# A change to a kernel

A Trainium2 kernel in raw Bass. Each change is traced through the code before it is run; then its result is given, and at the end why.

## The inputs

From the reference program:

~~~python
D_MODEL = 2048
BATCH = 1
SEQ = 256
DEPTH = 2
DEC_BATCH = 1
DEC_SEQ = 64
PAST_LEN = 256
CHUNK = 64
N_A = (DEPTH + 1) // 2
N_C = DEPTH // 2
EPS = 1e-6
RET_HEADS = 8
RET_DK = 128
RET_DV = 128
RET_WIDTH = RET_HEADS * RET_DV
POOL_WINDOWS = (2, 4, 8, 16)
POOL_GROUPS = 4
POOL_WIDTH = D_MODEL // 2
POOL_GROUP_DIM = POOL_WIDTH // POOL_GROUPS
POOL_BUF = max(POOL_WINDOWS) - 1
IN_A = 2 * RET_HEADS * RET_DK + 2 * RET_WIDTH + POOL_WIDTH
ML_HEADS = 8
ML_DK = 128
ML_DV = 256
ML_QK = ML_HEADS * ML_DK
ML_V = ML_HEADS * ML_DV
ML_CONV = 4
IN_C = 2 * ML_QK + 2 * ML_V + 2 * ML_HEADS
D_FF = 5632
FFN_CONV = 3
kernel_name = 'streaming_retention_pool_mlstm_convffn'
_drawn_inputs = setup_inputs
def setup_inputs(seed: int = 0) -> dict:
    key = jax.random.key(seed)
    ks = iter(jax.random.split(key, 40))
    nrm = lambda shape, scale: scale * jax.random.normal(next(ks), shape, jnp.float32)
    return {
        'x_prompt': nrm((BATCH, SEQ, D_MODEL), 1.0),
        'x_sample': nrm((DEC_BATCH, DEC_SEQ, D_MODEL), 1.0),
        'state_ret': nrm((N_A, DEC_BATCH, RET_HEADS, RET_DK, RET_DV), 0.3),
        'cache_pool': nrm((N_A, DEC_BATCH, POOL_BUF, POOL_WIDTH), 1.0),
        'state_mlstm_C': nrm((N_C, DEC_BATCH, ML_HEADS, ML_DK, ML_DV), 0.3),
        'state_mlstm_n': nrm((N_C, DEC_BATCH, ML_HEADS, ML_DK), 0.3),
        'state_mlstm_m': nrm((N_C, DEC_BATCH, ML_HEADS), 1.0),
        'cache_mlstm_conv': nrm((N_C, DEC_BATCH, ML_CONV - 1, 2 * ML_QK), 1.0),
        'cache_ffn_conv': nrm((DEPTH, DEC_BATCH, FFN_CONV - 1, D_FF), 1.0),
        'norm_mix': 1.0 + nrm((DEPTH, D_MODEL), 0.02),
        'norm_ffn': 1.0 + nrm((DEPTH, D_MODEL), 0.02),
        'norm_final': 1.0 + nrm((D_MODEL,), 0.02),
        'w_in_a': nrm((N_A, D_MODEL, IN_A), D_MODEL ** -0.5),
        'w_pool': nrm((N_A, POOL_GROUPS, POOL_GROUP_DIM, POOL_GROUP_DIM), POOL_GROUP_DIM ** -0.5),
        'pool_scale': 1.0 + nrm((N_A, POOL_WIDTH), 0.1),
        'w_out_a': nrm((N_A, RET_WIDTH + POOL_WIDTH, D_MODEL), (RET_WIDTH + POOL_WIDTH) ** -0.5),
        'w_in_c': nrm((N_C, D_MODEL, IN_C), D_MODEL ** -0.5),
        'conv_c_w': nrm((N_C, ML_CONV, 2 * ML_QK), 0.5),
        'conv_c_b': nrm((N_C, 2 * ML_QK), 0.01),
        'b_i': nrm((N_C, ML_HEADS), 0.1),
        'b_f': jnp.linspace(3.0, 6.0, ML_HEADS, dtype=jnp.float32)[None, :] + nrm((N_C, ML_HEADS), 0.1),
        'ml_norm': 1.0 + nrm((N_C, ML_V), 0.02),
        'w_out_c': nrm((N_C, ML_V, D_MODEL), ML_V ** -0.5),
        'w_up': nrm((DEPTH, D_MODEL, D_FF), D_MODEL ** -0.5),
        'w_gate': nrm((DEPTH, D_MODEL, D_FF), D_MODEL ** -0.5),
        'ffn_conv_w': nrm((DEPTH, FFN_CONV, D_FF), 0.6),
        'ffn_conv_b': nrm((DEPTH, D_FF), 0.01),
        'w_down': nrm((DEPTH, D_FF, D_MODEL), D_FF ** -0.5),
    }
def setup_inputs(seed=0):
    import zlib
    import numpy as np
    out = dict(_drawn_inputs(seed))
    spreads = {}
    factors = {'norm_final': 2.91, 'ml_norm': 7.11, 'ffn_conv_b': 7.157}
    for name, (base, spread) in spreads.items():
        noise = np.random.default_rng([zlib.crc32(name.encode()), seed]).standard_normal(out[name].shape)
        drawn = base * np.exp(spread * noise) if base else spread * noise
        out[name] = __import__('jax').numpy.asarray(drawn.astype(out[name].dtype))
    for name, factor in factors.items():
        out[name] = (out[name] * factor).astype(out[name].dtype)
    return out
~~~

## The kernel

This version passes the check below. Parts that the changes do not touch are left out, as marked.

~~~python
from contextlib import ExitStack, contextmanager
import numpy as np
import concourse.bass as bass
from concourse import mybir
F32 = mybir.dt.float32
F32R = mybir.dt.float32r
ALU = mybir.AluOpType
ACT = mybir.ActivationFunctionType
P = 128
D_MODEL, SEQ, DEC_SEQ, PAST_LEN = 2048, 256, 64, 256
T = SEQ + DEC_SEQ
HEADS, DK = 8, 128
# ... lines 13 to 16 left out
KT = D_MODEL // P
# ... lines 18 to 20 left out
UK, UM = 4, 2
UW = UK * UM * P
WIDE_LO = 512 - T
AHEAD = RING - 1
U_HEADS = 0
U_POOL = U_HEADS + HEADS * 8
U_OUTA = U_POOL + POOL_GROUPS * 4
U_FFN0 = U_OUTA + KT // UM * 4
FFN_UNITS = FT // UM * 8 + KT // UM * FT // UK
U_ML = U_FFN0 + FFN_UNITS
U_GATES = U_ML + 4
GATE_UNITS = 2
U_OUTC = U_ML + GATE_UNITS + HEADS * 12
U_FFN1 = U_OUTC + KT // UM * 4
UNITS = U_FFN1 + FFN_UNITS
# ... lines 36 to 38 left out
PR_FFN0 = PR_OUTA + KT // UM
FFN_PAIRS = FT + len(BLOCKS) * KT // UM
FFN_GROUPS = FFN_PAIRS // 2
OUT_GROUPS = KT // UM // 2
PR_ML = PR_FFN0 + FFN_PAIRS
PR_OUTC = PR_ML + HEADS * 3
PR_FFN1 = PR_OUTC + KT // UM
# ... lines 46 to 48 left out
        self.at, self.width = {}, 0
    def add(self, name, width):
        self.at[name] = (self.width, width)
# ... lines 52 to 66 left out
class Count:
    def __init__(self, sem):
        self.sem, self.base, self.n, self.i, self.per = sem, 0, 0, None, 0
    def inc(self, ins):
        ins.then_inc(self.sem, 1)
        self.n += 1
# ... lines 73 to 87 left out
class Unit:
    def __init__(self, first, i=None, per=0):
        assert per % RING == 0
        self.first, self.i, self.per = first, i, per
        self.slot = first % RING
    def plus(self, k):
        return Unit(self.first + k, self.i, self.per)
    def number(self, add=0):
        return self.first + add if self.i is None else self.i * self.per + (self.first + add)
    def turn(self, scale, add):
        known = self.first // RING * scale + add
        return known if self.i is None else self.i * (self.per // RING * scale) + known
    @property
    def exists(self):
        return self.first < UNITS
def trunk_kernel(nc, x_in, weights, w_pool_in, cols_in, consts_in, ret_tables_in, ret_state_in, ml_state_in,
                 y_out, ret_out, pool_out, c_out, m_out, conv_out, ffn_out, m_scratch):
    with ExitStack() as ctx:
# ... lines 106 to 115 left out
        rt = sb("rt", T)
        sq_sum, sq_one = sb("sq_sum", T), sb("sq_one", T)
        std = sb("std", T)
# ... lines 119 to 121 left out
        used = [0]
        HALF = T // 2
        def piece(width, restart=False):
            if restart:
                used[0] = 0
            at = used[0]
            used[0] += width
            assert used[0] <= WORK, used
# ... lines 130 to 135 left out
        heads_only = used[0]
        first_sq = work[:, heads_only + 6 * T:heads_only + 6 * T + 16 * T]
        q_t, k_pad = piece(T), piece(3 * P)
        k_blocks_at = used[0]
# ... lines 140 to 147 left out
        v_blocks_at = used[0]
# ... lines 149 to 181 left out
        low_both = piece(4 * T)
        low_gate, low_up = low_both[:, 0:2 * T], low_both[:, 2 * T:4 * T]
        left, left_t = piece(4 * P), piece(4 * P)
# ... lines 185 to 192 stand in the diff
            return work[:, at:at + 3 * P].rearrange("p (n s a) -> p n s a", n=3, s=4)
        k_blocks, v_blocks = token_blocks(k_blocks_at), token_blocks(v_blocks_at)
        def turned_block(turned, s, f):
# ... lines 196 to 198 left out
        def two(ap, width=T):
            return ap.rearrange("p (m t) -> p m t", m=2)
        def tile(ap, t):
            return ap[:, bass.ds(t * T, T)]
        def tiles(ap, t):
            return ap[:, bass.ds(t * T, 2 * T)]
# ... lines 205 to 208 left out
        def highs(ap, t):
            return two(ap[:, bass.ds(t * 2 * T, 4 * T)], 2 * T)[:, :, 0:T]
        def lows(ap, t):
            return two(ap[:, bass.ds(t * 2 * T, 4 * T)], 2 * T)[:, :, T:2 * T]
# ... lines 213 to 215 left out
        eps, eps4 = con[:, CON["eps"]:CON["eps"] + 1], con[:, CON["eps4"]:CON["eps4"] + 1]
        late = con[:, CON["late"]:CON["late"] + SEQ]
        def blocks(ap, width):
# ... lines 219 to 224 stand in the diff
            return gb[:, 2 * b:2 * b + 2, 0:T]
        def lows_of(b):
            return gb[:, 2 * b:2 * b + 2, T:T + WIDE_LO]
        left_bank = ab[:, 1, :].rearrange("p (u c) -> p u c", u=2)
        def both(ap):
            return ap.unsqueeze(1).to_broadcast([P, 2, T])
        def sems(text):
            return [sem(name) for name in text.split()]
# ... lines 233 to 235 left out
        zeros_ready, first_a_hi, first_w_hi, first_a, first_w = sems(
            "zeros_ready first_a_hi first_w_hi first_a first_w")
        mix_loaded, cols_loaded, con_loaded, w_pool_loaded, ret_table_loaded, ret_s0_loaded, c_loaded = sems(
            "mix_loaded cols_loaded con_loaded w_pool_loaded ret_table_loaded ret_s0_loaded c_loaded")
        ret_stored, c_stored, y_stored, rows_stored = sems("ret_stored c_stored y_stored rows_stored")
        hi_ready, lo_ready, unit_used, pair_taken = sems("hi_ready lo_ready unit_used pair_taken")
        a_hi_ready, a_ready, sq_done, pool_step = sems("a_hi_ready a_ready sq_done pool_step")
        norm_sum, norm_std, rt_ready = sems("norm_sum norm_std rt_ready")
        first_squares, first_sum, last_added, last_squares, z_ready, rt_half = sems(
            "first_squares first_sum last_added last_squares z_ready rt_half")
        dve_step, = sems("dve_step")
        qk_raw, qk_ready, ret_intra, v_tok_ready, ret_state, mix_ready = sems(
            "qk_raw qk_ready ret_intra v_tok_ready ret_state mix_ready")
        ret_scores, ret_summed, ret_sq_sum = sems("ret_scores ret_summed ret_sq_sum")
        v_turned, v_tok_act, k_turned, k_tok_ready, k_tok_act, gate_ready = sems(
            "v_turned v_tok_act k_turned k_tok_ready k_tok_act gate_ready")
        gate_tanh, ret_sq, ret_std, mix_hi = sems("gate_tanh ret_sq ret_std mix_hi")
        b_ready, = sems("b_ready")
        pooled_ready, pool_summed, pool_hi = sems("pooled_ready pool_summed pool_hi")
        conv_ready, up_ready, f_ready, gelu_ready, up_hi = sems("conv_ready up_ready f_ready gelu_ready up_hi")
        gates_dve, gates_act, gates_turned, gates_tok = sems(
            "gates_dve gates_act gates_turned gates_tok")
        rows_in_dram, m_loaded = sems("rows_in_dram m_loaded")
        qk_conv, qk_tanh_ready, qk_silu, late_ready, iw_ready, dw_ready, ml_intra, vm_tok_ready = sems(
            "qk_conv qk_tanh_ready qk_silu late_ready iw_ready dw_ready ml_intra vm_tok_ready")
        ml_scores, vm_turned, ml_summed, num_sq_ready, ml_state, ml_var, ml_std, ml_rs = sems(
# ... lines 262 to 268 stand in the diff
            out, f = [], 0
            for k in BLOCKS:
                down_unit, down_pair = unit0 + 4 * k, pair0 + k
                out.append((f, k, unit0, pair0, down_unit, down_pair))
                unit0, pair0, f = down_unit + KT // UM * (k // UK), down_pair + KT // UM, f + k
# ... lines 274 to 276 left out
        def _(sp):
            def load(u):
                if u.i is not None or u.first >= RING:
# ... lines 280 to 283 left out
            def loads(first, count):
                with sp.Fori(0, count // RING) as i:
                    for j in range(RING):
                        load(Unit(first + j, i, RING))
            def head_row(array, h):
                return array[bass.ds(h, 1)].rearrange("o p n -> p (o n)")
            def load_x(n, first, count):
                q = slice(first * T, (first + count) * T)
                sp.dma_start(x[:, q], x_in[:, q]).then_inc(x_loaded[n], 16)
            for k in range(UK):
                part = slice(k * UM * P, (k + 1) * UM * P)
# ... lines 295 to 322 left out
            first = U_HEADS + HEADS * 8 + 8
            loads(first, 8)
            sp.wait_ge(ret_state, HEADS)
            sp.dma_start(ret_out[HEADS - 1], s_new).then_inc(ret_stored, 16)
            loads(first + 8, U_FFN0 + 32 - first - 8)
# ... lines 328 to 333 left out
            def load_m(h):
                sp.dma_start(m_b, m_scratch[bass.ds(h, 1)].to_broadcast([P, TP])).then_inc(m_loaded, 16)
# ... lines 336 to 354 left out
            sp.wait_ge(ml_state, HEADS)
            sp.dma_start(c_out[HEADS - 1], c_new).then_inc(c_stored, 16)
            sp.dma_start(conv_out, conv_rows).then_inc(rows_stored, 16)
            sp.dma_start(m_out, g_m[0:HEADS, 0:2]).then_inc(rows_stored, 16)
# ... lines 359 to 374 stand in the diff
            def add_square(t, sem_, at):
                pool.wait_ge(pool_step, step.value())
                pool.wait_ge(sem_, at)
                pool.wait_ge(cols_loaded, 16)
                step.inc(nc.gpsimd.tensor_tensor(sq_one[:], tile(x, t), tile(x, t), ALU.mult))
                pool.wait_ge(pool_step, step.value())
                step.inc(nc.gpsimd.tensor_tensor(sq_sum[:], sq_sum[:], sq_one[:], ALU.add))
            def squares(norm, pair, pairs=KT // 2):
                if norm > 1:
                    pool.wait_ge(norm_sum, norm)
                step.inc(nc.gpsimd.memset(sq_sum[:], 0.0))
# ... lines 386 to 389 left out
                nc.gpsimd.tensor_copy(sq_one[:, 0:1], sq_sum[:, 0:1]).then_inc(sq_done, 1)
            squares(1, PR_OUTA)
            squares(2, PR_ML - KT // 2)
            squares(3, PR_OUTC)
# ... lines 394 to 402 stand in the diff
                pe.wait_ge(lo_ready, u.number(1))
                if kg == 0 and taken is not None:
                    pe.wait_ge(pair_taken, taken)
                for m in range(outs):
                    for k in range(UK):
                        at = u.slot * UW + (k * outs + m) * P
                        hi, lo = high(act, kg * UK + k), low(act, kg * UK + k)
                        for n, (w, v) in enumerate(((w_hi, hi), (w_hi, lo), (w_lo, hi))):
                            last = nc.tensor.matmul(bank(b, m), w[:, at:at + P], v,
                                                    start=kg == k == n == 0,
                                                    stop=kg == groups - 1 and k == UK - 1 and n == 2)
                last.then_inc(unit_used, 1)
            def left_of(u, q, quads, act, out):
                for k in range(UK):
                    t = (q * UK + k) * 2 * T + T + WIDE_LO
# ... lines 418 to 421 left out
            def wide_quad(u, q, quads, act, taken, group, apart=False, fresh=None, out=left_bank):
# ... lines 423 to 429 left out
                def next_left():
                    if final:
                        return
                    if fresh is not None:
                        pe.wait_ge(fresh[0], fresh[1] + fresh[2] * (q + 2))
                    pe.wait_ge(hi_ready, u.number(4))
# ... lines 436 to 464 stand in the diff
                        low_weights(p)
                late = fresh is not None and q == quads - 2
                high_weights(0)
                if not late:
                    next_left()
                high_weights(1)
                if late:
                    next_left()
                if not low_first:
                    for p in range(2):
                        low_weights(p)
# ... lines 476 to 530 left out
            def warm_up():
                pe.wait_ge(zeros_ready, 1)
                for n in range(3):
                    small(ab[:, 1, 0:T], std[:, 0:P], std[:])
            def first_unit():
                for k in range(UK):
# ... lines 537 to 544 left out
                    for m in range(UM):
                        at, hi, lo = (k * UM + m) * P, high(a, k), low(a, k)
                        for n, (w, v) in enumerate(((w_hi, hi), (w_hi, lo), (w_lo, hi))):
                            last = nc.tensor.matmul(bank(0, m), w[:, at:at + P], v,
                                                    start=k == n == 0, stop=False)
                last.then_inc(unit_used, 1)
# ... lines 551 to 590 left out
            def ffn(unit0, pair0, k_norm, a_base, f_base, group, last=False):
                for n, (f, k, u0, p0, down_u, down_p) in enumerate(ffn_blocks(unit0, pair0)):
# ... lines 593 to 619 left out
            def gate_unit(g):
                u = Unit(U_GATES + g)
                pe.wait_ge(lo_ready, u.number(1))
                for k in range(2 * UK):
                    at, kk = u.slot * UW + k * P, g * 2 * UK + k
                    for n, v in enumerate((high(a, kk), low(a, kk))):
# ... lines 626 to 628 left out
                last.then_inc(unit_used, 1)
# ... lines 630 to 634 left out
            def ml_scores_of(h):
# ... lines 636 to 638 left out
                for n, at in enumerate((0, P, s)):
# ... lines 640 to 726 left out
        def _(act):
            def split(u):
# ... lines 729 to 731 left out
                if u.i is not None or u.first >= RING:
                    act.wait_ge(unit_used, u.number(1 - RING))
                at = u.slot * UW
                nc.scalar.activation(w_hi[:, at:at + UW], raw[:, at:at + UW], ACT.Copy).then_inc(hi_ready, 1)
            def a_upper(p, weight, sem_, at):
                act.wait_ge(sem_, at)
                act.wait_ge(mix_loaded if weight == "mix0" else cols_loaded, 16)
                for m in range(2):
                    last = nc.scalar.activation(high(a, p * 2 + m), tile(x, p * 2 + m), ACT.Copy,
                                                scale=col(weight, p * 2, m))
                last.then_inc(a_hi_ready, 1)
            def norm(k):
                act.wait_ge(norm_sum, k + 1)
                nc.scalar.activation(std[:], ab[:, 0, 0:T], ACT.Sqrt, scale=1.0 / D_MODEL, bias=eps)\
# ... lines 746 to 749 left out
            def ret_place_v(h):
                act.wait_ge(v_turned, h + 1)
                for s in (0, 2):
                    for f in range(4):
                        last = nc.scalar.activation(token_rows(v_tok, s, f), turned_block(v_blocks, s, f), ACT.Copy)
                last.then_inc(v_tok_act, 1)
            def ret_place_k(h):
                act.wait_ge(k_turned, h + 1)
                for s in (0, 2):
                    for f in range(4):
                        last = nc.scalar.activation(token_rows(k_tok, s, f), turned_block(k_blocks, s, f), ACT.Copy)
                last.then_inc(k_tok_act, 1)
            def ret_squares(h):
                act.wait_ge(ret_summed, h + 1)
                nc.scalar.activation(mix, ab[:, 3, 0:T], ACT.Copy)
# ... lines 765 to 769 left out
            def ret_mix(h):
                act.wait_ge(mix_ready, h + 1)
                act.wait_ge(cols_loaded, 16)
                nc.scalar.activation(high(b, h), mix, ACT.Copy).then_inc(mix_hi, 1)
# ... lines 774 to 783 left out
            def pool_upper(j):
                act.wait_ge(pool_summed, j + 1)
                for m in range(2):
                    last = nc.scalar.activation(high(b, HEADS + 2 * j + m), ab[:, 2 + m, 0:T], ACT.Copy,
                                                scale=col("pool_scale", 0, 2 * (POOL_GROUPS - 1 - j) + m))
                last.then_inc(pool_hi, 1)
            def first_part(k):
                act.wait_ge(x_loaded[min(k, 2)], 16)
                nc.scalar.activation(high(a, k), tile(x, k), ACT.Copy, scale=col("mix0", k))\
                    .then_inc(a_hi_ready if k % 2 else first_a_hi, 1)
                at = slice(k * UM * P, (k + 1) * UM * P)
                act.wait_ge(first_raw[k] if k < UK - 1 else raw_loaded[0], 16)
                nc.scalar.activation(w_hi[:, at], raw[:, at], ACT.Copy)\
                    .then_inc(first_w_hi if k < UK - 1 else hi_ready, 1)
            act.dma_start(cols[:, 0:KT], cols_in[:, 0:KT]).then_inc(mix_loaded, 16)
            for n, (first, count) in enumerate(((0, 1), (1, 1), (2, 2))):
                at = slice(first * T, (first + count) * T)
# ... lines 801 to 844 left out
            def place_left(group, half):
                act.wait_ge(left_turned, group + 1)
                if half == 0:
                    act.wait_ge(left_added, group)
                for tokens in (2 * half, 2 * half + 1):
                    for feats in range(4):
                        last = nc.scalar.activation(left_t_blocks[feats * 32:(feats + 1) * 32, :, tokens, :],
                                                    left_blocks[tokens * 32:(tokens + 1) * 32, :, feats, :], ACT.Copy)
                last.then_inc(left_placed, 1)
            def out_groups(unit0, pair0, weight, extra, group):
# ... lines 855 to 867 left out
                a_upper(KT // UM - 2, weight, pair_taken, pair0 + KT // UM - 1)
# ... lines 869 to 872 left out
            def ffn_gelu(g):
                act.wait_ge(conv_ready, g + 1)
                nc.scalar.activation(g_act, g_conv, ACT.Gelu_apprx_tanh).then_inc(gelu_ready, 1)
            def ffn_upper(g, t):
# ... lines 877 to 887 stand in the diff
                    for j in range(8):
                        split(Unit(u0 + AHEAD + j))
                        if j == 1 and n == 0:
                            a_upper(KT // UM - 1, weight, pair_taken, p0)
# ... lines 892 to 920 left out
                    else:
                        for m in range(1, 4):
                            for j in range(2 * quads):
                                split(Unit(down_u + AHEAD + 2 * quads * m + j))
                                if j in (1, 2):
# ... lines 926 to 928 left out
                                    else:
                                        act.wait_ge(pair_taken, down_p + done + 1)
                                        z_of(done)
# ... lines 932 to 934 left out
                if next_weight:
                    a_upper(KT // UM - 2, next_weight, pair_taken, down_p + KT // UM - 1)
                else:
                    act.wait_ge(pair_taken, down_p + KT // UM - 1)
                    z_of(KT // UM - 2)
            ffn(U_FFN0, PR_FFN0, 1, 0, "ffn0", "mix1", OUT_GROUPS)
            H8 = slice(0, HEADS)
# ... lines 942 to 957 left out
            def qk_tanh_of(h):
                act.wait_ge(qk_conv, h + 1)
                nc.scalar.activation(two(qk_tanh, QW), qk, ACT.Tanh, scale=0.5).then_inc(qk_tanh_ready, 1)
# ... lines 961 to 971 left out
            def ml_h(h):
                act.wait_ge(ml_rs, h + 1)
                for n in range(3):
                    last = nc.scalar.activation(h_n[:, n * ML_DV:(n + 1) * ML_DV], ab[:, n, 0:ML_DV], ACT.Copy,
# ... lines 976 to 980 left out
            def ml_upper(h):
                act.wait_ge(ml_y, h + 1)
                act.wait_ge(cols_loaded, 16)
                for m in range(2):
                    last = nc.scalar.activation(high(b, h * 2 + m), o_z[:, m * T:(m + 1) * T], ACT.Copy,
# ... lines 986 to 1003 left out
            for j in range(12 + GATE_UNITS):
                split(Unit(U_ML + AHEAD + j))
                if j == 1:
                    a_upper(KT // UM - 1, "mix1", pair_taken, PR_ML)
# ... lines 1008 to 1032 left out
            out_groups(U_OUTC, PR_OUTC, "ffn1", lambda j: ml_tail(HEADS - 1, j), OUT_GROUPS + FFN_GROUPS)
            ffn(U_FFN1, PR_FFN1, 3, FT // 2, "ffn1", None, 2 * OUT_GROUPS + FFN_GROUPS)
            nc.scalar.preload_act_table(ACT.Sqrt)
            for m in range(2):
# ... lines 1037 to 1044 stand in the diff
            V = nc.vector
            def own():
                dve.wait_ge(dve_step, step.value())
            def split(u):
# ... lines 1049 to 1052 left out
                if u.i is None and U_GATES <= u.first < U_GATES + GATE_UNITS:
# ... lines 1054 to 1065 left out
            def norm(k):
                dve.wait_ge(norm_std, k + 1)
                V.reciprocal(rt[:], std[:]).then_inc(rt_ready, 1)
                dve.wait_ge(rt_ready, k + 1)
            def used(u_last):
                dve.wait_ge(unit_used, u_last)
            def turn_left(group, bank=1):
                dve.wait_ge(left_summed, group + 1)
                dve.wait_ge(left_placed, group * 2)
                V.transpose(left, ab[:, bank, :]).then_inc(left_turned, 1)
            def place_rest(group):
                dve.wait_ge(left_turned, group + 1)
                for tokens in (2, 3):
                    for feats in range(4):
                        last = V.tensor_copy(left_t_blocks[feats * 32:(feats + 1) * 32, :, tokens, :],
                                             left_blocks[tokens * 32:(tokens + 1) * 32, :, feats, :])
                last.then_inc(left_placed, 1)
            def left_to_x(group, p):
                dve.wait_ge(left_placed, group * 2 + 2)
                at = x[:, bass.ds(p * 2 * T, 4 * T)].rearrange("p (m t) -> p m t", m=4)[:, :, WIDE_LO:T]
                V.tensor_tensor(at, at, left_t.rearrange("p (m t) -> p m t", m=4), ALU.add).then_inc(left_added, 1)
                dve.wait_ge(left_added, group + 1)
            def add_wide_to_x(p, b, units, taken):
                own()
                used(units)
                step.inc(V.tensor_tensor(two(tiles(x, p * 2)), banks(b), two(tiles(x, p * 2)), ALU.add))
                own()
                V.tensor_tensor(two(tiles(x, p * 2))[:, :, 0:WIDE_LO], lows_of(b),
                                two(tiles(x, p * 2))[:, :, 0:WIDE_LO], ALU.add).then_inc(pair_taken, 1)
                dve.wait_ge(pair_taken, taken)
            half = slice(0, P // 2), slice(P // 2, P)
            def ret_rotated(h, units, cos, sin):
                used(units)
                for dst, swap, m in ((q_t, q_swap, 0), (k_t, k_swap, 1)):
                    V.tensor_tensor(dst, bank(0, m), cos, ALU.mult)
                    V.tensor_tensor(swap[half[0], :], bank(0, m)[half[1], :], sin[half[1], :], ALU.mult)
                    last = V.tensor_tensor(swap[half[1], :], bank(0, m)[half[0], :], sin[half[0], :], ALU.mult)
# ... lines 1103 to 1113 left out
            def first_qk_scaled():
                dve.wait_ge(qk_raw, 1)
                V.tensor_tensor(q_t, q_t, rt[:], ALU.mult)
                V.tensor_tensor(k_t, k_t, rt[:], ALU.mult).then_inc(qk_ready, 1)
# ... lines 1118 to 1126 left out
            def ret_turn_k(h):
                dve.wait_ge(ret_table_loaded, h * 16 + 16)
                step.inc(V.tensor_tensor(k_swap, k_t, ret_table[:, T:RET_TABLE], ALU.mult))
                own()
# ... lines 1131 to 1137 left out
            def ret_tail(h, j, stored=True):
                if j == 0:
                    used(h * 8 + 8)
                    V.tensor_tensor(v_t, bank(1, 0), rt[:], ALU.mult)
                    V.tensor_tensor(z_g, bank(1, 1), rt[:], ALU.mult).then_inc(pair_taken, 1)
# ... lines 1143 to 1161 left out
                if j == 6:
                    dve.wait_ge(gate_ready, h + 1)
                    dve.wait_ge(ret_std, h + 1)
                    step.inc(V.tensor_tensor(mix, mix, gate, ALU.mult))
                    step.inc(V.reciprocal(o_rs, o_std))
                    own()
# ... lines 1168 to 1173 left out
            def pool_steps(j, units, then=None):
                used(units)
# ... lines 1176 to 1179 left out
                ext, dst, other = two(pool_ext, EXT), two(pool_a, EXT), two(pool_b, EXT)
# ... lines 1181 to 1185 left out
                V.tensor_tensor(ext[:, :, POOL_BUF:POOL_BUF + SEQ], src[:, :, 0:SEQ], both(rt[:])[:, :, 0:SEQ],
                                ALU.mult)
                V.tensor_tensor(ext[:, :, s0:EXT], src[:, :, SEQ:T], both(rt[:])[:, :, SEQ:T], ALU.mult)\
# ... lines 1189 to 1197 left out
                for level in range(j + 1):
                    shift = 1 << level
                    width -= shift
                    step.inc(V.tensor_tensor(dst[:, :, 0:width], src[:, :, shift:shift + width],
                                             src[:, :, 0:width], ALU.add))
                    own()
# ... lines 1204 to 1207 left out
                step.inc(V.tensor_tensor(src[:, :, p0:p0 + 16], src[:, :, p0:p0 + 16],
                                         fix.unsqueeze(1).to_broadcast([P, 2, 16]), ALU.mult))
                own()
                V.scalar_tensor_tensor(two(pooled)[:, :, 0:SEQ], src[:, :, p0:p0 + SEQ], 1.0 / w,
                                       ext[:, :, POOL_BUF:POOL_BUF + SEQ], ALU.mult, ALU.subtract)
                V.scalar_tensor_tensor(two(pooled)[:, :, SEQ:T], src[:, :, d0:d0 + DEC_SEQ], 1.0 / w,
# ... lines 1214 to 1220 left out
            def first_part(k):
# ... lines 1222 to 1231 left out
                at = slice(k * UM * P, (k + 1) * UM * P)
                V.tensor_tensor(w_lo[:, at], raw[:, at], w_hi[:, at].bitcast(F32), ALU.subtract)\
                    .then_inc(first_w if k < UK - 1 else lo_ready, 1)
            V.memset(std[:], 0.0).then_inc(zeros_ready, 1)
# ... lines 1236 to 1249 left out
            step.inc(V.tensor_tensor(first_sq[:, 0:w], first_sq[:, 0:w], first_sq[:, w:2 * w], ALU.add))
            own()
# ... lines 1252 to 1254 left out
            for w in (4 * T, 2 * T):
                step.inc(V.tensor_tensor(first_sq[:, 0:w], first_sq[:, 0:w], first_sq[:, w:2 * w], ALU.add))
                own()
            V.tensor_tensor(first_sq[:, 0:T], first_sq[:, 0:T], first_sq[:, T:2 * T], ALU.add).then_inc(first_sum, 1)
            split(Unit(10))
            for j in range(8):
                split(Unit(8 + AHEAD + j))
                if j == 0:
                    norm(0)
                    V.memset(two(pool_ext, EXT)[:, :, 0:POOL_BUF], 0.0)
# ... lines 1265 to 1267 left out
                    V.tensor_tensor(cos_r, con[:, CON["cos"]:CON["cos"] + T], rt[:], ALU.mult)
                    step.inc(V.tensor_tensor(sin_r, con[:, CON["sin"]:CON["sin"] + T], rt[:], ALU.mult))
# ... lines 1270 to 1357 left out
            def ffn_conv(layer, t, g):
# ... lines 1359 to 1361 left out
                for n in range(FFN_CONV):
                    for m in range(2):
# ... lines 1364 to 1367 left out
                        else:
                            if m == 0:
                                own()
                            ins = V.scalar_tensor_tensor(conv[:, m, :], ext[:, m, n:n + GW], w, conv[:, m, :],
# ... lines 1372 to 1377 left out
            def ffn_up(units, group, u):
# ... lines 1379 to 1381 left out
                V.tensor_tensor(two(up), banks(1), r, ALU.mult).then_inc(pair_taken, 1)
# ... lines 1383 to 1401 left out
            def ffn_lower(g, t):
                dve.wait_ge(up_hi, g + 1)
                V.tensor_tensor(lows(b, t), two(up), highs(b, t).bitcast(F32), ALU.subtract).then_inc(f_ready, 1)
# ... lines 1405 to 1502 left out
            def gates(j):
                if j == 0:
# ... lines 1505 to 1512 left out
                    step.inc(V.scalar_tensor_tensor(g_f[H8, :], g_f[H8, :], cols[H8, COL["b_f"]:COL["b_f"] + 1],
                                                    g_l[H8, :], ALU.add, ALU.add))
                    own()
                    V.scalar_tensor_tensor(g_e[H8, :], g_f[H8, :], -1.0, g_f[H8, :], ALU.mult, ALU.max)\
                        .then_inc(gates_dve, 1)
                if j == 1:
# ... lines 1519 to 1522 left out
                    step.inc(V.reciprocal(g_e[H8, :], g_b[H8, :]))
                    own()
                    step.inc(V.tensor_tensor(g_u[H8, :], g_u[H8, :], g_e[H8, :], ALU.mult))
                if j == 2:
                    dve.wait_ge(gates_act, 2)
                    own()
                    step.inc(V.tensor_tensor(g_l[H8, :], g_l[H8, :], g_u[H8, :], ALU.subtract))
                    own()
                    step.inc(V.scalar_tensor_tensor(g_f[H8, :], g_f[H8, :], 0.0, g_l[H8, :], ALU.min,
                                                    ALU.subtract))
                    own()
# ... lines 1534 to 1536 left out
                    step.inc(ins)
                    own()
                    step.inc(V.tensor_tensor(g_pair[H8, 0:T], g_i[H8, :], g_b[H8, :], ALU.subtract))
                    own()
                    V.tensor_tensor_scan(g_rows[H8, 0:SEQ], g_pair[H8, 0:SEQ], g_pair[H8, 0:SEQ], 0.0,
                                         ALU.max, ALU.max)
                    step.inc(V.tensor_tensor_scan(g_rows[H8, SEQ:T], g_pair[H8, SEQ:T], g_pair[H8, SEQ:T],
                                                  cols[H8, COL["m0"]:COL["m0"] + 1], ALU.max, ALU.max))
                    own()
# ... lines 1546 to 1553 left out
            def ml_qk(h, units, b):
                used(units)
                ext, z = two(qk_ext, QE), qk
# ... lines 1557 to 1559 left out
                V.tensor_tensor(ext[:, :, 3:3 + SEQ], banks(b)[:, :, 0:SEQ], both(rt[:])[:, :, 0:SEQ], ALU.mult)
                V.tensor_tensor(ext[:, :, s0:QE], banks(b)[:, :, SEQ:T], both(rt[:])[:, :, SEQ:T], ALU.mult)\
# ... lines 1562 to 1564 left out
                for n in range(ML_CONV):
                    for m in range(2):
# ... lines 1567 to 1570 left out
                        else:
                            if m == 0:
                                own()
                            ins = V.scalar_tensor_tensor(z[:, m, :], ext[:, m, n:n + QW], w, z[:, m, :],
                                                         ALU.mult, ALU.add)
                    if n < ML_CONV - 1:
                        step.inc(ins)
# ... lines 1578 to 1581 left out
            def ml_silu(h):
                dve.wait_ge(qk_conv, h + 1)
                dve.wait_ge(qk_tanh_ready, h + 1)
                V.scalar_tensor_tensor(qk, two(qk_tanh, QW), 1.0, qk, ALU.add, ALU.mult).then_inc(qk_silu, 1)
            def gate_of(n, h, at=0):
                return g_tok[:, bass.ds(h + (n * P + at), 1)]
            def ml_late(h):
                dve.wait_ge(m_loaded, h * 16 + 16)
                for n, (dst, src, t) in enumerate(((0, 0, SEQ), (SEQ, P, P), (TP, SEQ, P))):
# ... lines 1591 to 1602 left out
            def ml_v(h, units, b):
                used(units)
                V.tensor_tensor(two(vm_pad, TP)[:, :, 0:T], banks(b), both(rt[:]), ALU.mult).then_inc(pair_taken, 1)
# ... lines 1606 to 1621 left out
            def ml_var_of(h):
                den = ab[:, 0:3, ML_DV:VW]
                step.inc(V.scalar_tensor_tensor(floor_.unsqueeze(2), den, -1.0,
                                                blocks(g_tok, P)[:, :, bass.ds(h + 64, 1)], ALU.mult, ALU.max))
                own()
                step.inc(V.tensor_tensor(floor_.unsqueeze(2), floor_.unsqueeze(2), den, ALU.max))
                own()
                step.inc(V.scalar_tensor_tensor(floor_sq, floor_, EPS, floor_, ALU.mult, ALU.mult))
                step.inc(V.tensor_reduce(m_std, blocks(num_sq, ML_DV), mybir.AxisListType.X, ALU.add))
                own()
                step.inc(V.scalar_tensor_tensor(m_std, m_std, 1.0 / ML_DV, floor_sq, ALU.mult, ALU.add))
                own()
                V.tensor_scalar(m_std, m_std, 2.0 ** -110, 2.0 ** 110, ALU.max, ALU.min).then_inc(ml_var, 1)
            def ml_rs_of(h):
                dve.wait_ge(ml_std, h + 1)
                V.reciprocal(m_rs, m_std).then_inc(ml_rs, 1)
            def ml_o(h, units, b):
                used(units)
                V.tensor_tensor(two(o_z), banks(b), both(rt[:]), ALU.mult).then_inc(pair_taken, 1)
            def ml_gate(h):
                dve.wait_ge(o_tanh_ready, h + 1)
                dve.wait_ge(h_turned, h + 1)
                V.scalar_tensor_tensor(two(o_z), two(o_tanh), 1.0, ab[:, 0:2, 0:T], ALU.add, ALU.mult)\
# ... lines 1645 to 1658 left out
            def ml_steps(h, j, first, b):
                if j == 4:
                    ml_qk(h, first + 4, b)
# ... lines 1662 to 1667 left out
                if j == 8:
                    ml_v(h, first + 8, 1 - b)
# ... lines 1670 to 1676 left out
            V.memset(two(qk_ext, QE)[:, :, 0:3], 0.0)
            V.memset(qk_pad.rearrange("p (m t) -> p m t", m=2)[:, :, QW:QP], 0.0)
            V.memset(two(vm_pad, TP)[:, :, T:TP], 0.0)
# ... lines 1680 to 1683 left out
            for j in range(12 + GATE_UNITS):
                if j == 0:
                    add_wide_to_x(KT // UM - 1, 1, U_ML, PR_ML)
# ... lines 1687 to 1689 left out
                if j == 2:
                    a_lower(KT // UM - 2, "mix1", 23)
                    a_lower(KT // UM - 1, "mix1", 24)
# ... lines 1693 to 1724 left out
            with counted(dve, HEADS // 2 - 1, [(step, 16)]) as i:
                for d in range(2):
                    first = i * 24 + (U_ML + GATE_UNITS + 24 + 12 * d)
                    for j in range(12):
                        split(Unit(U_ML + AHEAD + GATE_UNITS + 24 + 12 * d + j, i, 24))
                        if j == 0:
                            ml_o(i * 2 + (1 + d), first, 1 - d)
                        ml_tail(i * 2 + (1 + d), j)
                        ml_steps(i * 2 + (2 + d), j, first, d)
            def extra_c(j):
                if j == 0:
                    ml_o(HEADS - 1, U_OUTC, 1)
                    split(Unit(U_OUTC + AHEAD))
                ml_tail(HEADS - 1, j)
            out_groups(U_OUTC, PR_OUTC, "ffn1", 24, extra_c, OUT_GROUPS + FFN_GROUPS, bank=3)
# ... lines 1740 to 1762 stand in the diff
    assert PAST_LEN == SEQ
    inv = (1.0 / (np.float32(10000.0) ** np.linspace(0.0, 1.0, DK // 2, dtype=np.float32))).astype(np.float32)
    ang = (pos[:, None] * inv[None, :]).astype(np.float32).astype(np.float64).T
# ... lines 1766 to 1768 left out
        at, width = CON.at[name]
# ... lines 1770 to 1788 left out
def units_of(w):
    k, m = w.shape
    return w.reshape(k // (UK * P), UK, P, m // (UM * P), UM * P).transpose(3, 0, 2, 1, 4).reshape(-1, P, UW)
def kernel(**inputs):
# ... lines 1793 to 1795 left out
    weights = np.zeros((UNITS, P, UW), np.float32)
# ... lines 1797 to 1819 left out
    for layer, at in ((0, U_FFN0), (1, U_FFN1)):
        f = 0
        for k in BLOCKS:
            rows = slice(f * P, (f + k) * P)
# ... lines 1824 to 1827 left out
            n = KT // UM * (k // UK)
# ... lines 1829 to 1842 left out
        at, width = COL.at[name]
# ... lines 1844 to 1891 left out
~~~

## The check

Each version is built for the chip and then run in the instruction-level simulator with its race detector on. The run must end, and the outputs must be finite and agree with the reference within bounds. A version can fail by a data race, a semaphore race, a deadlock, NaN or inf, wrong values, a read of memory that it has not written, or a refusal by the build. The simulator fills memory that was never written with NaN and refuses most reads of bytes that still belong to an earlier tile.

## Change 1, to the kernel above

~~~diff
--- before.py
+++ after.py
@@ -185,8 +185,8 @@
         left_blocks, left_t_blocks = (v.rearrange("p (m b t) -> p m b t", m=4, b=4) for v in (left, left_t))
         sq_last, z = piece(2 * T), piece(KT * T)
         sq_before = low_gate
-        def y_piece(ap, g):
-            return ap[:, g * KT // 2 * HALF:(g + 1) * KT // 2 * HALF]
+        def y_piece(ap, half, first, last):
+            return ap[:, (half * KT + first) * HALF:(half * KT + last) * HALF]
         def z_tile(t):
             return z.rearrange("p (h k t) -> p h k t", h=2, k=KT)[:, :, t, :]
         def token_blocks(at):
@@ -219,6 +219,7 @@
             return ap.rearrange("p (n t) -> p n t", n=3)[:, :, 0:width]
         gb = ctx.enter_context(nc.psum_tensor("gb", [P, 4, 512], F32))
         ab = ctx.enter_context(nc.psum_tensor("ab", [P, 4, 512], F32))
+        rt_halves = ab[:, 3, 0:HALF], ab[:, 2, 0:HALF]
         def bank(b, m):
             return gb[:, 2 * b + m, 0:T]
         def banks(b):
@@ -262,7 +263,8 @@
             "ml_scores vm_turned ml_summed num_sq_ready ml_state ml_var ml_std ml_rs")
         h_ready, h_turned, o_tanh_ready, ml_y, ml_y_hi, ml_b_ready = sems(
             "h_ready h_turned o_tanh_ready ml_y ml_y_hi ml_b_ready")
-        y_ready, y_ready_pool = sems("y_ready y_ready_pool")
+        y_ready, y_ready_pool, rt_copied, last_half = sems(
+            "y_ready y_ready_pool rt_copied last_half")
         gate_scaled, left_summed, left_turned, left_placed, left_added, squares_before = sems(
             "gate_scaled left_summed left_turned left_placed left_added squares_before")
         def ffn_blocks(unit0, pair0):
@@ -359,16 +361,24 @@
             loads(U_OUTC + 12, UNITS - U_OUTC - 12)
             sp.wait_ge(f_ready, FT)
             sp.dma_start(ffn_out, ffn_rows[:]).then_inc(rows_stored, 16)
-            for g in range(4):
-                if g == 1:
-                    sp.wait_ge(y_ready_pool, 1)
-                else:
-                    sp.wait_ge(y_ready, max(g, 1))
-                sp.dma_start(y_piece(y_out, g), y_piece(z, g)).then_inc(y_stored, 16)
+            def store_y(half, first, last):
+                sp.dma_start(y_piece(y_out, half, first, last), y_piece(z, half, first, last)).then_inc(y_stored, 16)
+            sp.wait_ge(y_ready_pool, 1)
+            store_y(0, 0, 4)
+            sp.wait_ge(y_ready, 1)
+            store_y(1, 0, 6)
+            sp.wait_ge(y_ready, 2)
+            store_y(1, 6, 11)
+            sp.wait_ge(y_ready_pool, 2)
+            store_y(0, 4, 10)
+            sp.wait_ge(y_ready, 3)
+            store_y(0, 10, 16)
+            sp.wait_ge(y_ready, 4)
+            store_y(1, 11, 16)
             sp.wait_ge(ret_stored, 16 * HEADS)
             sp.wait_ge(c_stored, 16 * HEADS)
             sp.wait_ge(rows_stored, 16 * 4)
-            sp.wait_ge(y_stored, 16 * 4)
+            sp.wait_ge(y_stored, 16 * 6)
         @block.gpsimd
         def _(pool):
             step = Count(pool_step)
@@ -394,9 +404,10 @@
             squares(4, PR_END - KT // 2, KT // 2 - 2)
             pool.wait_ge(z_ready, KT // UM)
             pool.wait_ge(rt_half, 1)
-            y = y_piece(z, 1).rearrange("p (k t) -> p k t", k=KT // 2)
-            nc.gpsimd.tensor_tensor(y, y, rt[:, 0:HALF].unsqueeze(1).to_broadcast([P, KT // 2, HALF]), ALU.mult)\
-                .then_inc(y_ready_pool, 1)
+            for first, last in ((0, 4), (4, 10)):
+                y = y_piece(z, 0, first, last).rearrange("p (k t) -> p k t", k=last - first)
+                nc.gpsimd.tensor_tensor(y, y, rt[:, 0:HALF].unsqueeze(1).to_broadcast([P, last - first, HALF]),
+                                        ALU.mult).then_inc(y_ready_pool, 1)
         @block.tensor
         def _(pe):
             def unit(u, kg, groups, act, b, taken=None, outs=UM):
@@ -436,29 +447,30 @@
                     last = left_of(u.plus(2), q + 1, quads, act, out)
                     if q + 1 == quads - 1:
                         last.then_inc(left_summed, 1)
-                def high_weights(p):
+                def high_weights(p, ms=range(UM)):
                     if q == 0:
                         pe.wait_ge(pair_taken, taken + p)
-                    for m in range(UM):
+                    for m in ms:
                         for k in range(UK):
                             at, t = u.plus(p).slot * UW + (k * UM + m) * P, (q * UK + k) * 2 * T
                             last = nc.tensor.matmul(gb[:, 2 * p + m, :], w_hi[:, at:at + P], act[:, t:t + 512],
                                                     start=q == k == 0, stop=final and low_first and k == UK - 1)
                     if low_first:
                         last.then_inc(unit_used, 1)
-                def low_weights(p):
+                def low_weights(p, ms=range(UM)):
                     pe.wait_ge(lo_ready, u.number(p + 1))
-                    for m in range(UM):
+                    for m in ms:
                         for k in range(UK):
                             at, t = u.plus(p).slot * UW + (k * UM + m) * P, (q * UK + k) * 2 * T
                             last = nc.tensor.matmul(bank(p, m), w_lo[:, at:at + P], act[:, t:t + T],
                                                     start=False, stop=final and not low_first and k == UK - 1)
                     if not low_first:
-                        last.then_inc(unit_used, 1)
+                        last.then_inc(unit_used if UM - 1 in ms else last_half, 1)
                 if apart and final:
                     for p in range(2):
-                        high_weights(p)
-                        low_weights(p)
+                        for ms in ((0, 1),) if p == 0 else ((0,), (1,)):
+                            high_weights(p, ms)
+                            low_weights(p, ms)
                     return
                 if low_first:
                     for p in range(2):
@@ -877,11 +889,12 @@
                 act.wait_ge(up_ready, g + 1)
                 act.wait_ge(cols_loaded, 16)
                 nc.scalar.activation(highs(b, t), two(up), ACT.Copy).then_inc(up_hi, 1)
-            def z_of(p):
-                for m in range(2):
+            def z_of(p, ms=(0, 1)):
+                for m in ms:
                     last = nc.scalar.activation(z_tile(p * 2 + m), two(tile(x, p * 2 + m), HALF), ACT.Copy,
                                                 scale=col("final", p * 2, m))
-                last.then_inc(z_ready, 1)
+                if 1 in ms:
+                    last.then_inc(z_ready, 1)
             def ffn(unit0, pair0, k_norm, g0, weight, next_weight, group):
                 for n, (f, k, u0, p0, down_u, down_p) in enumerate(ffn_blocks(unit0, pair0)):
                     g = g0 + f // 2
@@ -1037,8 +1050,10 @@
                 act.wait_ge(last_added, m + 1)
                 nc.scalar.activation(sq_last[:, m * T:(m + 1) * T], tile(x, KT - 2 + m), ACT.Square)\
                     .then_inc(last_squares, 1)
-            z_of(KT // UM - 1)
+                z_of(KT // UM - 1, (m,))
             norm(4)
+            act.wait_ge(rt_half, 1)
+            nc.scalar.activation(rt_halves[0], rt[:, 0:HALF], ACT.Copy).then_inc(rt_copied, 1)
         @block.vector
         def _(dve):
             step = Count(dve_step)
@@ -1740,23 +1755,26 @@
             ffn(1, U_FFN1, PR_FFN1, 3, FT // 2, "ffn1", None, 32, 2 * OUT_GROUPS + FFN_GROUPS)
             before = x[:, (KT - 4) * T:(KT - 2) * T]
             V.tensor_tensor(sq_before, before, before, ALU.mult).then_inc(squares_before, 1)
-            used(UNITS)
             for m in range(2):
+                if m == 0:
+                    dve.wait_ge(last_half, 1)
+                else:
+                    used(UNITS)
                 step.inc(V.tensor_tensor(tile(x, KT - 2 + m), bank(1, m), tile(x, KT - 2 + m), ALU.add))
-            own()
-            for m in range(2):
+                own()
                 t = x[:, (KT - 2 + m) * T:(KT - 2 + m) * T + WIDE_LO]
                 V.tensor_tensor(t, lows_of(1)[:, m, :], t, ALU.add).then_inc(last_added, 1)
             dve.wait_ge(norm_std, 5)
             dve.wait_ge(z_ready, KT // UM)
-            for tokens in range(2):
-                at = slice(tokens * HALF, (tokens + 1) * HALF)
-                V.reciprocal(rt[:, at], std[:, at]).then_inc(rt_half, 1)
-                dve.wait_ge(rt_half, tokens + 1)
-                for half in range(tokens + 1):
-                    y = y_piece(z, 2 * tokens + half).rearrange("p (k t) -> p k t", k=KT // 2)
-                    V.tensor_tensor(y, y, rt[:, at].unsqueeze(1).to_broadcast([P, KT // 2, HALF]), ALU.mult)\
-                        .then_inc(y_ready, 1)
+            V.reciprocal(rt[:, 0:HALF], std[:, 0:HALF]).then_inc(rt_half, 1)
+            V.reciprocal(rt_halves[1], std[:, HALF:T]).then_inc(rt_half, 1)
+            dve.wait_ge(rt_half, 2)
+            for half, first, last in ((1, 0, 6), (1, 6, 11), (0, 10, 16), (1, 11, 16)):
+                if half == 0:
+                    dve.wait_ge(rt_copied, 1)
+                y = y_piece(z, half, first, last).rearrange("p (k t) -> p k t", k=last - first)
+                V.tensor_tensor(y, y, rt_halves[half].unsqueeze(1).to_broadcast([P, last - first, HALF]), ALU.mult)\
+                    .then_inc(y_ready, 1)
     return nc
 def shape_constants():
     pos = np.arange(T, dtype=np.float32)
~~~

### Trace

1. The hunks, in order.
- `y_piece` now slices z and y_out by (half, first, last) in units of HALF = 160 columns.
- `rt_halves` names PSUM `ab[:, 3, 0:HALF]` and `ab[:, 2, 0:HALF]`.
- New semaphores `rt_copied`, `last_half`.
- SP: six stores, waits on `y_ready_pool` 1, 2 and `y_ready` 1 to 4, `y_stored` 96.
- GpSimd: two scalings of half 0, tiles 0:4 and 4:10, two increments.
- PE: `high_weights` and `low_weights` take `ms`; the final `apart` quad splits p = 1 into m = 0 and m = 1; `last_half` is incremented.
- ACT: `z_of` takes `ms` and increments `z_ready` only with m = 1.
- ACT tail: `z_of` per m; copy of `rt[:, 0:HALF]` into bank 3 of `ab`.
- DVE tail: per-m adds; second reciprocal into bank 2 of `ab`; four scalings read PSUM.

2. Does the tiling of z cover everything once? `z_tile` views z as (h k t), h = 2, k = 16, t = 160. Piece (half, first, last) covers columns (16·half + first)·160 to (16·half + last)·160. Half 0: GpSimd 0:4 and 4:10, DVE 10:16. Half 1: DVE 0:6, 6:11, 11:16. No overlap, no gap. (1, 11, 16) ends at 32·160 = 5120 = KT·T, in bounds.

3. Do the SP waits match the producers? DVE order: (1,0,6) gives y_ready 1, (1,6,11) gives 2, (0,10,16) gives 3, (1,11,16) gives 4. SP stores (1,0,6) after 1, (1,6,11) after 2, (0,10,16) after 3, (1,11,16) after 4. GpSimd gives 1 for (0,0,4) and 2 for (0,4,10), matching the two SP waits. Each semaphore has one producing engine. Six stores of 16 give 96 = `16 * 6`. The y_out regions are disjoint.

4. PE counts. In the `apart and final` branch, p = 0 runs ms = (0, 1): `UM - 1 in ms` holds and `unit_used` is incremented if `not low_first`. p = 1 runs ms = (0,), which increments `last_half`, then ms = (1,), which increments `unit_used`. That makes two `unit_used` increments, as before, provided `low_first` is false. With `low_first` true, `high_weights` would increment three times and `last_half` never. The definition of `low_first` and the callers that pass `apart` are left out. The old branch ran high then low, and the stop flag of low is `final and not low_first`, so the accumulation closes on its last matmul only with `low_first` false; that agrees with the new code. If the `apart and final` branch were taken more than once, `wait_ge(last_half, 1)` would be met early; the printed `ffn(..., last=False)` on PE carries a flag for the last one, and its use is not printed.

5. PSUM banks of the split. p = 1, m = 0 writes `gb[:, 2, :]`; m = 1 writes `gb[:, 3, :]`. `start=q == k == 0` stays per bank. The Trainium skill, page "PSUM — Partial Sum Buffer", states that matmuls start and complete in program order and that collisions go by bank × quadrant. So `last_half` on the last low matmul of bank 2 covers all writes to it. DVE reads `bank(1, 0)` and `lows_of(1)[:, 0, :]`, both bank 2, while PE writes bank 3: different banks. For m = 1, `used(UNITS)` precedes the read of bank 3.

6. DVE adds. Trip m = 0: add into tile 14 with `step.inc`, `own()`, add of the lows, `last_added` = 1. Trip m = 1: the same on tile 15, `last_added` = 2. Step count: two increments, as before. Is tile 14 ordered after its earlier DVE writers, such as `left_to_x`, which ends with its own wait on `left_added`? That wait closes it for that writer, and `add_wide_to_x` ends with a wait on `pair_taken`. The line before reads tiles 12 and 13 only.

7. ACT tail. For m = 0: wait `last_added` 1, Square of tile 14, then `z_of(7, (0,))` reads tile 14 and writes `z_tile(14)` with no increment. For m = 1: wait 2, Square, `z_of(7, (1,))`, `z_ready` incremented once. Total stays KT // UM = 8. The increment rides on the later of two instructions writing different tiles; the PSUM page gives ScalarE a strict FIFO queue. Tile 14 is read while DVE writes tile 15: disjoint bytes.

8. The `rt_half` counts. Both increments come from DVE, in order. GpSimd waits for 1 and reads `rt[:, 0:HALF]`, SBUF, legal for it. ACT waits for 1, reads the same bytes, writes bank 3 of `ab` in fp32, a 4-byte write, legal. DVE waits for 2 before reading `rt_halves[1]`, which closes its same-engine read after write. DVE waits `rt_copied` 1 before the (0,10,16) piece. No cycle: `norm_std` 5 (ACT) leads to `rt_half` (DVE), then `rt_copied` (ACT), then the DVE read.

9. Is the write to `rt[:, 0:HALF]` changed? It follows `norm_std` 5 and `z_ready` 8 as before. `rt[:, HALF:T]` is no longer written at the end, and no printed tail line reads it; half 1 takes its factor from `rt_halves[1]`, computed from `std[:, HALF:T]`. Values agree.

10. Concurrent PSUM use in the tail. ACT writes `ab` bank 3 while DVE writes and reads `ab` bank 2: different banks. DVE reads bank 3 only after `rt_copied`. ACT's `norm(4)` reads bank 0 before. Each DVE scaling has one PSUM tensor input, which the PSUM page allows; the broadcast over k has step 0 inside the partition.

11. Are banks 2 and 3 of `ab` free of earlier users? The printed users: `ret_squares` and `pool_upper` in layer 0, `ml_h` and `ml_var_of` on banks 0:3, `turn_left` with `bank=3` in the out-C groups. All feed x, on which the final norm depends. The new writes follow `norm_std` 5 on DVE and `rt_half` 1 on ACT; these follow `norm_sum` 5 from PE, after all earlier matmuls if the norm-sum matmul is PE's last. DVE's own earlier reads of banks 2 and 3 lie many `own()` waits back, and ACT's write is ordered after them through `rt_half`. ACT's reads of bank 2 precede its `norm_std` increment. Which banks the final norm-sum matmuls use is left out; ACT reads the sum from `ab[:, 0, 0:T]`.

12. DVE neighbours. The second reciprocal follows the first with different outputs and disjoint `std` inputs. The four scalings touch disjoint z pieces in place. With one SBUF tensor input each, they do not form the two-quadrant pair. GpSimd's two instructions touch disjoint columns on the same partitions.

13. Weighing. No printed line yields a race, a count mismatch or an illegal operand. The riskiest new accesses are the DVE read of `gb` bank 2 under `dve.wait_ge(last_half, 1)`, closed by the `last_half` increment on that bank's final matmul, and the ACT write into `ab` bank 3, closed by `act.wait_ge(rt_half, 1)` before and `dve.wait_ge(rt_copied, 1)` after. What remains open lies in unprinted lines (`low_first`, the callers of `apart`, writers of tiles 14 and 15 in the last group). The forecast is a pass.

Verdict before the run: it passes the check (chance of passing: 77 in 100).

### Result

The version passed the check. It also gave the right result on a Trainium2 chip.

## Why change 1 passed

A near version failed with a data race:

~~~text
PsumBankConflict: PSUM bank conflict (core 0): DVE READ(gb) and the earlier PE WRITE(gb) both use PSUM bank 2, partitions 0-31, and nothing orders them: the earlier instruction is PE instruction #15238 and engine DVE is only synchronized with PE instructions through #15234.
Prior Instruction I-17610 :  PE Matmult out=[dt.float32@gb_set+1024:[[2048, 128], [1, 320]]] in=[dt.float32r@b_set+7040:[[10240, 128], [1, 320]], dt.float32r@w_lo_set+1792:[[4096, 128], [1, 128]]] start_tensor_calc=False stop_tensor_calc=True tile_size=(128, 128) tile_position=(0, 0)  update:S[last_low]++1
[cut]
~~~

From that version to this one (the hunks that bear on the fault; 5 others are left out):

~~~diff
--- before.py
+++ after.py
@@ -448,8 +448,8 @@
                     if q + 1 == quads - 1:
                         last.then_inc(left_summed, 1)
-                def high_weights(p, told=False):
+                def high_weights(p, ms=range(UM)):
                     if q == 0:
                         pe.wait_ge(pair_taken, taken + p)
-                    for m in range(UM):
+                    for m in ms:
                         for k in range(UK):
                             at, t = u.plus(p).slot * UW + (k * UM + m) * P, (q * UK + k) * 2 * T
@@ -458,21 +458,18 @@
                     if low_first:
                         last.then_inc(unit_used, 1)
-                    elif told:
-                        last.then_inc(last_high, 1)
-                def low_weights(p, told=False):
+                def low_weights(p, ms=range(UM)):
                     pe.wait_ge(lo_ready, u.number(p + 1))
-                    for m in range(UM):
+                    for m in ms:
                         for k in range(UK):
                             at, t = u.plus(p).slot * UW + (k * UM + m) * P, (q * UK + k) * 2 * T
                             last = nc.tensor.matmul(bank(p, m), w_lo[:, at:at + P], act[:, t:t + T],
                                                     start=False, stop=final and not low_first and k == UK - 1)
-                        if told and m == 0:
-                            last.then_inc(last_low, 1)
                     if not low_first:
-                        last.then_inc(unit_used, 1)
+                        last.then_inc(unit_used if UM - 1 in ms else last_half, 1)
                 if apart and final:
                     for p in range(2):
-                        high_weights(p, p == 1)
-                        low_weights(p, p == 1)
+                        for ms in ((0, 1),) if p == 0 else ((0,), (1,)):
+                            high_weights(p, ms)
+                            low_weights(p, ms)
                     return
                 if low_first:
@@ -1758,23 +1756,24 @@
             before = x[:, (KT - 4) * T:(KT - 2) * T]
             V.tensor_tensor(sq_before, before, before, ALU.mult).then_inc(squares_before, 1)
-            dve.wait_ge(last_high, 1)
-            t = two(tiles(x, KT - 2))[:, :, 0:WIDE_LO]
-            step.inc(V.tensor_tensor(t, lows_of(1), t, ALU.add))
-            own()
             for m in range(2):
                 if m == 0:
-                    dve.wait_ge(last_low, 1)
+                    dve.wait_ge(last_half, 1)
                 else:
                     used(UNITS)
-                V.tensor_tensor(tile(x, KT - 2 + m), bank(1, m), tile(x, KT - 2 + m), ALU.add).then_inc(last_added, 1)
+                step.inc(V.tensor_tensor(tile(x, KT - 2 + m), bank(1, m), tile(x, KT - 2 + m), ALU.add))
+                own()
+                t = x[:, (KT - 2 + m) * T:(KT - 2 + m) * T + WIDE_LO]
+                V.tensor_tensor(t, lows_of(1)[:, m, :], t, ALU.add).then_inc(last_added, 1)
             dve.wait_ge(norm_std, 5)
             dve.wait_ge(z_ready, KT // UM)
-            for half, pieces in enumerate((((0, 6),), ((0, 6), (6, 12), (12, 16)))):
-                V.reciprocal(rt_halves[half], std[:, half * HALF:(half + 1) * HALF]).then_inc(rt_half, 1)
-                dve.wait_ge(rt_half, half + 1)
-                for first, last in pieces:
-                    y = y_piece(z, half, first, last).rearrange("p (k t) -> p k t", k=last - first)
-                    V.tensor_tensor(y, y, rt_halves[half].unsqueeze(1).to_broadcast([P, last - first, HALF]), ALU.mult)\
-                        .then_inc(y_ready, 1)
+            V.reciprocal(rt[:, 0:HALF], std[:, 0:HALF]).then_inc(rt_half, 1)
+            V.reciprocal(rt_halves[1], std[:, HALF:T]).then_inc(rt_half, 1)
+            dve.wait_ge(rt_half, 2)
+            for half, first, last in ((1, 0, 6), (1, 6, 11), (0, 10, 16), (1, 11, 16)):
+                if half == 0:
+                    dve.wait_ge(rt_copied, 1)
+                y = y_piece(z, half, first, last).rearrange("p (k t) -> p k t", k=last - first)
+                V.tensor_tensor(y, y, rt_halves[half].unsqueeze(1).to_broadcast([P, last - first, HALF]), ALU.mult)\
+                    .then_inc(y_ready, 1)
     return nc
 def shape_constants():
~~~

The most exposed place is the early DVE read of `gb` bank 2. The rule comes from the Trainium skill, page "PSUM — Partial Sum Buffer": two engines collide on one bank × quadrant even at disjoint columns. The message applies the same rule.

The near version read `lows_of(1)`, columns 320:512 of banks 2 and 3, after `dve.wait_ge(last_high, 1)`, while `low_weights` could still be writing `bank(1, m)`, columns 0:320. The message names I-17610, which writes 320 columns at `gb_set+1024` (1024/512 = bank 2) and increments `last_low`. DVE was synchronized through #15234, four instructions before #15238, which matches the `UK` = 4 low matmuls of m = 0. The DVE instruction is cut from the message; the only printed DVE read of bank 2 between the waits on `last_high` and `last_low` is `V.tensor_tensor(t, lows_of(1), t, ALU.add)`. That version on a chip: not run.

This version keeps that matmul and the read of the lows. PE now finishes one bank at a time, through `((0,), (1,))`, and `last.then_inc(unit_used if UM - 1 in ms else last_half, 1)` rides on bank 2's final matmul. Both DVE reads of bank 2, `bank(1, m)` and `lows_of(1)[:, m, :]`, follow `dve.wait_ge(last_half, 1)`. Both reads of bank 3 follow `used(UNITS)`.

The trace in hindsight. Step 5 decided it: `last_half` follows the last write to bank 2, and DVE stays off bank 3 until `used(UNITS)`.

Step 4 rested on left-out lines (`low_first`, the callers of `apart`), step 6 on unprinted writers of tiles 14 and 15, and step 11 on the unprinted final norm-sum matmuls and the guess "All feed x". Step 7 took ScalarE's FIFO queue as enough for one `z_ready` increment to cover `z_tile(14)`.

The pass settles these for the checker: no deadlock, no early `last_half`, no conflict on `ab` banks 2 and 3. The near version's `last_low` increment on a matmul with `stop_tensor_calc=True` agrees with `low_first` being false.

To carry over. When a change lets VectorE start reading PSUM before a matmul group ends, check that its wait is met by the last matmul writing that bank, whatever the columns, and that the matmuls still running target another bank.
